# A change to a kernel

A Trainium2 kernel in raw Bass. Each change is traced through the code before it is run; then its result is given, and at the end why.

## The inputs

From the reference program:

~~~python
D_MODEL = 1024
BATCH = 1
SEQ = 128
DEPTH = 1
DEC_BATCH = 1
DEC_SEQ = 512
PAST_LEN = 256
GRID_W = 64
D_MIX = D_MODEL
N_MIXERS = 4
D_GROUP = D_MIX // N_MIXERS
MLSTM_HEADS = 4
MLSTM_DH = D_GROUP // MLSTM_HEADS
MLSTM_CHUNK = 64
GMLP_GROUPS = 4
GMLP_CHUNK = 128
GMLP_DG = D_GROUP // GMLP_GROUPS
POOL_WINDOWS = (2, 4, 8, 16)
POOL_DG = D_GROUP // len(POOL_WINDOWS)
CONV_W = 3
D_FF = 2816
FFN_CONV_W = 3
N_MOD = 6
N_GATE_COLS = 4 * MLSTM_HEADS
D_IN = 4 * D_GROUP + N_GATE_COLS + 2 * D_GROUP + D_GROUP + 3 * D_GROUP
EPS = 1e-6
POS_BASE = 10000.0
kernel_name = "hybrid_mlstm_gmlp_pool_conv_dit_step"
_drawn_inputs = setup_inputs
def setup_inputs(seed: int = 0) -> dict:
    key = jax.random.key(seed)
    ks = jax.random.split(key, 24)
    nrm = lambda k, s: jax.random.normal(k, s, jnp.float32)
    H = MLSTM_HEADS
    fg_base = jnp.linspace(3.0, 6.0, H, dtype=jnp.float32)
    zero_h = jnp.zeros((H,), jnp.float32)
    gate_base = jnp.stack([zero_h, fg_base, zero_h, fg_base], axis=0)
    return {
        "x_prompt": nrm(ks[0], (BATCH, SEQ, D_MODEL)),
        "x_sample": nrm(ks[1], (DEC_BATCH, DEC_SEQ, D_MODEL)),
        "state_C": 0.1 * nrm(ks[2], (DEC_BATCH, DEPTH, 2, H, MLSTM_DH, MLSTM_DH)),
        "state_n": 0.1 * nrm(ks[3], (DEC_BATCH, DEPTH, 2, H, MLSTM_DH)),
        "state_m": 0.5 * nrm(ks[4], (DEC_BATCH, DEPTH, 2, H)),
        "c": nrm(ks[5], (DEC_BATCH, D_MODEL)),
        "c_ctx": nrm(ks[6], (D_MODEL,)),
        "norm_g": 1.0 + 0.1 * nrm(ks[7], (DEPTH, 4, D_MODEL)),
        "ada_w": 0.5 * D_MODEL ** -0.5 * nrm(ks[8], (DEPTH, D_MODEL, N_MOD * D_MODEL)),
        "ada_b": 0.02 * nrm(ks[9], (DEPTH, N_MOD * D_MODEL)),
        "w_in": D_MODEL ** -0.5 * nrm(ks[10], (DEPTH, D_MODEL, D_IN)),
        "gate_b": gate_base[None] + 0.1 * nrm(ks[11], (DEPTH, 4, H)),
        "gmlp_ws": GMLP_CHUNK ** -0.5 * nrm(ks[12], (DEPTH, GMLP_GROUPS, GMLP_CHUNK, GMLP_CHUNK)),
        "gmlp_b": 1.0 + 0.1 * nrm(ks[13], (DEPTH, GMLP_GROUPS, GMLP_CHUNK)),
        "pool_w": POOL_DG ** -0.5 * nrm(ks[14], (DEPTH, len(POOL_WINDOWS), POOL_DG, POOL_DG)),
        "pool_scale": 1.0 + 0.1 * nrm(ks[15], (DEPTH, D_GROUP)),
        "conv_w": CONV_W ** -0.5 * nrm(ks[16], (DEPTH, CONV_W, D_GROUP)),
        "w_out": D_MIX ** -0.5 * nrm(ks[17], (DEPTH, D_MIX, D_MODEL)),
        "ffn_up": D_MODEL ** -0.5 * nrm(ks[18], (DEPTH, D_MODEL, 2 * D_FF)),
        "ffn_conv": FFN_CONV_W ** -0.5 * nrm(ks[19], (DEPTH, FFN_CONV_W, 2 * D_FF)),
        "ffn_down": D_FF ** -0.5 * nrm(ks[20], (DEPTH, D_FF, D_MODEL)),
    }
def setup_inputs(seed=0):
    import zlib
    import numpy as np
    out = dict(_drawn_inputs(seed))
    spreads = {}
    factors = {'state_C': 8.0, 'state_n': 5.874, 'state_m': 8.0, 'gmlp_b': 5.192, 'pool_scale': 6.499}
    for name, (base, spread) in spreads.items():
        noise = np.random.default_rng([zlib.crc32(name.encode()), seed]).standard_normal(out[name].shape)
        drawn = base * np.exp(spread * noise) if base else spread * noise
        out[name] = __import__('jax').numpy.asarray(drawn.astype(out[name].dtype))
    for name, factor in factors.items():
        out[name] = (out[name] * factor).astype(out[name].dtype)
    return out
~~~

## The kernel

This version passes the check below. Parts that the changes do not touch are left out, as marked.

~~~python
from contextlib import ExitStack
import concourse.bass as bass
from concourse import mybir
F32 = mybir.dt.float32
F32R = mybir.dt.float32r
BF16 = mybir.dt.bfloat16
ALU = mybir.AluOpType
ACT = mybir.ActivationFunctionType
P = 128
D = 1024
KC = D // P
TILES = 5
TOK = TILES * P
CTX = P
HALF = TOK // 2
HEADS, DH = 4, 64
DG = 256
D_FF = 2816
FT = D_FF // P
EPS = 1e-6
NEG = -1e30
SLOT = 4 * (DG + 16)
RING = 4
AHEAD = 3
Q0, K0, V0, O0, G0, GU0, GV0, PZ0, CB0, CC0, CX0 = 0, 256, 512, 768, 1024, 1040, 1296, 1552, 1808, 2064, 2320
# ... lines 26 to 42 stand in the diff
MUNITS = [(0, 0), (0, 1), (1, 0), (2, 0), (3, 0), (4, 0), (4, 1), (3, 1), (2, 1), (1, 1)]
OUT_ORDER = [6, 2, 7, 3, 4, 5, 0, 1]
PASS_TILES = [(0, 1, 2), (3, 4)]
# ... lines 46 to 53 left out
PLAN_DOWN = ([("ada", 11), ("k", 0, 0), ("k", 0, 1), ("p2", 11)] + [("k", 0, n) for n in range(2, FT)]
             + [("k", 1, 0), ("epi", 0), ("k", 1, 1), ("epi", 1), ("k", 1, 2), ("epi", 2)]
             + [("k", 1, n) for n in range(3, FT)] + [("epi", 3), ("epi", 4)])
def plan_units():
    units, upto = [], {}
    done_v = done_gv = False
    for s in PLAN:
# ... lines 61 to 67 stand in the diff
            units += [("vg", 0), ("vg", 1)]
            done_v = True
        elif s[0] == "gv" and not done_gv:
            units += [("gv", 0), ("gv", 1)]
            done_gv = True
        upto[s] = len(units)
# ... lines 74 to 88 left out
def plan_pairs(loops):
    readers = {"v": 2, "gf": 2, "ct": 2, "tr": 2}
    nfilled, ndrained, out = [0] * 4, [0] * 4, {}
    def use(key, pair, n):
        out[key] = (pair, nfilled[pair] + 1, ndrained[pair], ndrained[pair] + n)
        nfilled[pair] += 1
# ... lines 95 to 101 stand in the diff
            continue
        use(s, turn % 2, readers.get(s[0], 1))
        turn += 1
# ... lines 105 to 117 left out
def hybrid_trunk_layer(nc, x_prompt, x_sample, state_C, state_n, state_m, c, c_ctx, norm_g, ada_w, ada_b, w_in,
                       gate_b, gmlp_ws, gmlp_b, pool_w, pool_scale, conv_w, w_out, ffn_up, ffn_conv, ffn_down,
                       pos_row, pos_col, pool_edge, y_prompt, y_sample, new_C, new_n, new_m):
    LOOPS = 2 * FT // RING
    assert LOOPS * RING == 2 * FT
    UNITS, UPTO, UP0 = plan_units()
    assert UP0 % RING == 0
    USE = plan_pairs(LOOPS)
# ... lines 126 to 132 stand in the diff
    up_v = ffn_up[0].rearrange("(c p) n -> p c n", p=P)
    down_v = ffn_down[0].rearrange("(c p) n -> p c n", p=P)
    x_tile = [x_prompt[0]] + [x_sample[0, P * i:P * i + P, :] for i in range(TILES - 1)]
    y_tile = [y_prompt[0]] + [y_sample[0, P * i:P * i + P, :] for i in range(TILES - 1)]
    with ExitStack() as ctx:
# ... lines 138 to 146 left out
        def sb(name, shape, dt=F32):
            t, end = at(name, shape, dt, place["at"])
            place["at"] = (end + 31) // 32 * 32
            return t
        def sem(name):
            return ctx.enter_context(nc.semaphore(name))
        Hhi = sb("Hhi", [P, KC, TOK], F32R)
        Hlo = sb("Hlo", [P, KC, TOK], F32R)
        GATE = sb("GATE", [P, 2, D])
        RAW = sb("RAW", [P, RING, SLOT])
# ... lines 157 to 164 stand in the diff
        BCOL = sb("BCOL", [P, 6 * KC])
        SCOL = sb("SCOL", [P, 44])
        FW = sb("FW", [P, 3, 2 * FT])
        AMOD = sb("AMOD", [P, 2, 2, KC])
# ... lines 169 to 174 stand in the diff
        Y = sb("Y", [P, KC, TOK])
        QK = sb("QK", [P, 4, TOK])
        KT = sb("KT", [P, TILES, DG])
        V = sb("V", [P, TILES, DG])
        GV = sb("GV", [P, TILES, DG])
        WST = sb("WST", [P, 4, P])
        HA = sb("HA", [P, 2, TOK])
# ... lines 182 to 189 left out
        CST = sb("CST", [P, 2, 2, 2, P])
# ... lines 191 to 204 left out
        CND = sb("CND", [P, 2, KC])
        base = {}
# ... lines 207 to 212 left out
        POSC, _ = at("POSC", [P, 512], F32, base["QK"])
        POSR, _ = at("POSR", [P, 4, 512], F32, base["QK"] + 2048)
        XN, _ = at("XN", [P, 2, D], F32, base["KT"])
        SMALL, _ = at("SMALL", [44, P], F32, base["GV"])
        BROWS, _ = at("BROWS", [48, P], F32, base["GV"] + 512)
        FROWS, _ = at("FROWS", [44, 3, P], F32, base["GV"] + 1024)
        BSB, _ = at("BSB", [P, 2, P], F32, bg_at)
        CSO, _ = at("CSO", [P, 2, 2, DH], F32, base["Y"])
        BIG1, _ = at("BIG1", [36, TOK - CTX], F32, base["SA"] + 3072)
        WS, _ = at("WS", [P, 4, P], F32, base["GV"] + 2560)
        XS, _ = at("XS", [P, 2, D], F32, base["HA"])
        G2, _ = at("G2", [P, TILES, 2, 64], F32, base["SBb"])
        TMP, _ = at("TMP", [P, TOK], F32, base["SCb"])
# ... lines 226 to 230 left out
        ASLO, _ = at("ASLO", [P, 3, 392], F32R, r3)
# ... lines 232 to 240 left out
        raw_in = [sem(f"raw_in{i}") for i in range(RING)]
        hi_split, lo_split = sem("hi_split"), sem("lo_split")
        ada_used, chunk_used = sem("ada_used"), sem("chunk_used")
        filled = [sem(f"filled{i}") for i in range(4)]
        drained = [sem(f"drained{i}") for i in range(4)]
        consts_in, pool_in = sem("consts_in"), sem("pool_in")
        pos_in, pos_again = sem("pos_in"), sem("pos_again")
# ... lines 248 to 254 stand in the diff
        softplus, rows_ready = sem("softplus"), sem("rows_ready")
        psQ_even, psQ_full = sem("psQ_even"), sem("psQ_full")
        psM_full, psW_full = sem("psM_full"), sem("psW_full")
        psN_full, psC_full = sem("psN_full"), sem("psC_full")
        xe_ready, e_ready, we_ready = sem("xe_ready"), sem("e_ready"), sem("we_ready")
        s_ready, qw_ready, kw_ready = sem("s_ready"), sem("qw_ready"), sem("kw_ready")
        n_read, c_read, states_out = sem("n_read"), sem("c_read"), sem("states_out")
        pads_zero, conv_done, pooled = sem("pads_zero"), sem("conv_done"), sem("pooled")
        y_made, bg_in, bg_used = sem("y_made"), sem("bg_in"), sem("bg_used")
        x2_in, act_hi, act_lo = sem("x2_in"), sem("act_hi"), sem("act_lo")
        y_sq, y_root, x2_new = sem("y_sq"), sem("y_root"), sem("x2_new")
        n_sq, n_root, n_xn, n_lo = sem("n_sq"), sem("n_root"), sem("n_xn"), sem("n_lo")
        up_free, silu_out, ff_out, y_out = sem("up_free"), sem("silu_out"), sem("ff_out"), sem("y_out")
# ... lines 268 to 276 left out
        def cols(g):
            return slice(P * g, P * g + P)
        def wait_filled(eng, key):
            eng.wait_ge(filled[USE[key][0]], USE[key][1])
            return PAIR[USE[key][0]]
        def wait_free(eng, key):
            if USE[key][2]:
                eng.wait_ge(drained[USE[key][0]], USE[key][2])
            return PAIR[USE[key][0]]
        def wait_first_reader(eng, key):
            eng.wait_ge(drained[USE[key][0]], USE[key][2] + 1)
        def wait_copied(eng, key):
            eng.wait_ge(drained[USE[key][0]], USE[key][3])
        def raw_count(n):
            return 16 * sum(2 if UNITS[m][0] == "vg" else 1 for m in range(n % RING, n + 1, RING))
# ... lines 292 to 298 stand in the diff
        def slot_before(n):
            m = n - RING
            while m >= 0 and not is_split(m):
# ... lines 302 to 368 left out
        def _(sp):
            def source(u):
                if u[0] == "ada":
# ... lines 372 to 378 stand in the diff
                    q = u[1]
                    return [(0, 4, DG, win_v[:, 4 * q:4 * q + 4, V0:V0 + DG]),
# ... lines 381 to 383 left out
                return [(0, 1, D, (wout_v if u[0] == "out" else down_v)[:, u[1]:u[1] + 1, :])]
            def wait_raw(n):
                m = n - RING
# ... lines 387 to 393 stand in the diff
                slot = RAW[:, n % RING, :]
                for o, a, b, src in source(UNITS[n]):
                    if UNITS[n][0] == "vg":
# ... lines 397 to 399 left out
                    sp.dma_start(dst, src).then_inc(raw_in[n % RING], 16)
            consts = [(BROWS[:, :], ada_b[0].rearrange("(b n) -> b n", n=P)),
# ... lines 402 to 417 left out
            for s in range(RING):
                wait_raw(UP0 + s)
            with sp.Fori(0, LOOPS) as i:
                for s in range(RING):
                    sp.wait_ge(hi_split, i * RING + (splits_to[UP0] + s - RING + 1))
                    sp.wait_ge(lo_split, i * RING + (splits_to[UP0] + s - RING + 1))
                    col = i * (2 * P) + ((s // 2) * P + (s % 2) * D_FF)
                    sp.dma_start(RAW[:, s, 0:D].rearrange("p (a b) -> p a b", a=KC),
                                 up_v[:, :, bass.ds(col, P)]).then_inc(raw_in[s], 16)
# ... lines 427 to 432 left out
            sp.wait_ge(states_out, 16 * 8)
        @block.gpsimd
        def _(pool):
            made = [0]
            def make(ins):
                made[0] += 1
                ins.then_inc(pool_made, 1)
                pool.wait_ge(pool_made, made[0])
            make(pool.memset(IDENT[:, :], 0.0))
            make(pool.affine_select(out=IDENT[:, :], in_=IDENT[:, :], compare_op=ALU.not_equal, fill=1.0, base=0,
                                    pattern=[[-1, P]], channel_multiplier=1))
            make(pool.memset(ONES[:, :], 1.0))
            make(pool.memset(EPSC[:, :], EPS))
# ... lines 446 to 451 stand in the diff
            make(pool.affine_select(out=MASK[:, 1, :], in_=MASK[:, 1, :], compare_op=ALU.is_ge, fill=NEG, base=0,
                                    pattern=[[-1, P]], channel_multiplier=1))
            for d in range(2):
                for h in range(HEADS):
                    o = DH * (h % 2)
# ... lines 457 to 466 left out
            for d in range(2):
                pool.dma_start(M0[32 * d:32 * d + 4, :], state_m[0, 0, d].unsqueeze(1)).then_inc(pool_in, 16)
                for h in range(HEADS):
                    o = DH * (h % 2)
                    pool.dma_start(CST[o:o + DH, d, h // 2, 0, o:o + DH], state_C[0, 0, d, h]).then_inc(pool_in, 16)
            for w in range(4):
                o = DH * (w % 2)
                pool.dma_start(PWB[o:o + DH, w // 2, o:o + DH], pool_w[0, w]).then_inc(pool_in, 16)
# ... lines 475 to 484 left out
            wait_copied(pool, ("kt", 0))
            wait_copied(pool, ("kt", 1))
# ... lines 487 to 494 left out
            pool.wait_ge(y_made, 2)
            for g in range(TILES):
                pool.dma_start(X2[:, g, :], x_tile[g]).then_inc(x2_in, 16)
            for n in range(2):
                pool.dma_start(POSC[64 * n:64 * n + 64, :], pos_col).then_inc(pos_again, 16)
                pool.dma_start(POSR[64 * n:64 * n + 64, :, :], pos_row[n].partition_broadcast(64)).then_inc(pos_again, 16)
# ... lines 501 to 503 left out
        def _(act):
            n_link = [0]
            def link(ins):
                n_link[0] += 1
                ins.then_inc(alink, 1)
                act.wait_ge(alink, n_link[0])
            def load_x(g):
                act.dma_start(XS[:, g % 2, :], x_tile[g]).then_inc(x_in[g % 2], 16)
            act.dma_start(CND[:, 0, :], c_ctx.rearrange("(p c) -> p c", c=KC)).then_inc(cond_in, 16)
# ... lines 513 to 523 stand in the diff
                    u = split[0]
                    split[0] += 1
                    if not is_split(u):
                        continue
                    act.wait_ge(raw_in[u % RING], raw_count(u))
# ... lines 529 to 548 stand in the diff
            def modulate(k):
                scaled_copy(Y[:, k, 0:CTX], Y[:, k, 0:CTX], 0, 0, k)
# ... lines 551 to 557 stand in the diff
                        act.wait_ge(x_normed, TILES)
                    act.activation(QK[:, i, :].rearrange("p (h n) -> p h n", h=2), halves(t), ACT.Copy,
                                   scale=DH ** -0.5 if kind == "k" else 1.0).then_inc(drained[USE[s][0]], 1)
                elif kind == "v":
                    t = wait_filled(act, s)
                    g0, g1 = 2 * n, min(2 * n + 2, TILES)
                    act.activation(V[:, g0:g1, :], t[:, :].rearrange("p (g n) -> p g n", g=2)[:, 0:g1 - g0, 0:DG],
                                   ACT.Copy).then_inc(drained[USE[s][0]], 1)
                elif kind == "gi":
                    t = wait_filled(act, s)
                    act.activation(AR[:, :], t[0:64, 0:TOK], ACT.Copy).then_inc(drained[USE[s][0]], 1)
                elif kind == "gf":
                    t = wait_filled(act, s)
                    act.activation(LF[:, :], t[0:64, 0:TOK], ACT.Abs).then_inc(drained[USE[s][0]], 1)
                    wait_first_reader(act, s)
                    link(act.activation(LF[:, :], LF[:, :], ACT.Exp, scale=-1.0))
                    act.activation(LF[:, :], LF[:, :], ACT.Ln, bias=ONES[0:64, 0:1]).then_inc(softplus, 1)
                elif kind in ("kt", "gv"):
                    t = wait_filled(act, s)
                    g0, g1 = (0, 4) if n == 0 else (4, 5)
                    act.activation((KT if kind == "kt" else GV)[:, g0:g1, :],
                                   t[:, 0:DG * (g1 - g0)].rearrange("p (g n) -> p g n", n=DG),
                                   ACT.Copy).then_inc(drained[USE[s][0]], 1)
                elif kind == "ct":
                    t = wait_filled(act, s)
                    act.activation(COLS[:, :, 1, :], t[:, 0:TOK].rearrange("p (g k n) -> p g k n", g=TILES, k=2)[:, :, 1, :],
                                   ACT.Exp).then_inc(drained[USE[s][0]], 1)
# ... lines 585 to 614 left out
                elif kind == "pl":
                    t = wait_filled(act, s)
                    for a, b, o in ((0, CTX, 0), (512, 1024, CTX)):
                        last = act.activation(Y[:, 4 + n, o:o + b - a], t[:, a:b], ACT.Copy,
                                              scale=SCOL[:, 38 + n:39 + n])
# ... lines 620 to 655 left out
            def epilogue(stage, g):
# ... lines 657 to 661 left out
                act.activation(STAT[:, i, 1, g:g + 1], STAT[:, i, 0, g:g + 1], ACT.Sqrt, bias=EPSC[:, :],
                               scale=1.0 / D).then_inc(y_root, 1)
            for at_, s in enumerate(PLAN_OUT, len(PLAN)):
# ... lines 665 to 669 left out
                elif s[0] == "nrm":
# ... lines 671 to 675 left out
                    act.activation(STAT[:, 2, 1, g:g + 1], STAT[:, 2, 0, g:g + 1], ACT.Sqrt, bias=EPSC[:, :],
                                   scale=1.0 / D).then_inc(n_root, 1)
# ... lines 678 to 685 left out
            with act.Fori(0, LOOPS) as i:
                for s in range(RING):
# ... lines 688 to 691 left out
                    act.activation(WHI[:, u % RING, 0:D], RAW[:, u % RING, 0:D], ACT.Copy).then_inc(hi_split, 1)
                    pair, f, _, _ = USE[("up", s)]
                    q, r = s // 2, s % 2
                    act.wait_ge(filled[pair], i + f)
# ... lines 696 to 698 left out
                    last.then_inc(drained[pair], 1)
                    if r == 1:
                        act.wait_ge(up_free, i * RING + (RING + s + 1))
                        act.activation(CV[:, q, 1, :], CV[:, q, 1, :], ACT.Silu).then_inc(silu_out, 1)
            split[0] += 2 * FT
            act.wait_ge(ff_out, FT + 1)
# ... lines 705 to 713 left out
        def _(dve):
            n_link = [0]
            def link(ins):
                n_link[0] += 1
                ins.then_inc(vlink, 1)
                dve.wait_ge(vlink, n_link[0])
            split = [0]
            def split_to(n):
                while split[0] < n:
# ... lines 723 to 725 left out
                        continue
                    dve.wait_ge(hi_split, splits_to[u + 1])
                    wait_slot(dve, u)
# ... lines 729 to 745 stand in the diff
                                                    in0=MODC[:, 24 * sub + KC:24 * sub + 2 * KC, group], scalar=1.0,
                                                    in1=SCOL[:, 16 * sub:16 * sub + KC], op0=ALU.add, op1=ALU.mult)
                last.then_inc(mod2 if sub else mod1, 1)
            def shift_scale(s):
                t = wait_filled(dve, s)
                b, n = AD_BLOCKS[s[1]][0], len(AD_BLOCKS[s[1]])
                dve.tensor_tensor(MODC[:, b:b + n, :], t[:, 0:2 * n].rearrange("p (m g) -> p m g", g=2),
                                  BCOL[:, b:b + n].unsqueeze(2).to_broadcast([P, n, 2]), ALU.add)\
                    .then_inc(drained[USE[s][0]], 1)
# ... lines 755 to 800 stand in the diff
                dve.wait_ge(bg_in, 32 * (n + 1))
                c0 = 512 * (p % 2)
                for group in range(2):
                    last = dve.tensor_tensor(GATE[:, group, c0:c0 + 512], t[:, 512 * group:512 * group + 512],
                                             BG[:, 1, :], ALU.add)
                last.then_inc(drained[USE[key][0]], 1)
# ... lines 807 to 812 left out
            def gate_rows():
                dve.wait_ge(softplus, 1)
                link(dve.tensor_tensor(LF[:, :], NM[:, :], LF[:, :], ALU.subtract))
                dve.wait_ge(pool_made, made_all)
# ... lines 817 to 838 left out
                for d, r in ((0, slice(0, 4)), (1, slice(32, 36))):
                    for g in range(TILES):
                        if g:
# ... lines 842 to 844 left out
                            dve.tensor_scalar(WR[r, g, 0, :], NM[r, cols(g)], s1, None, op)
                        t = P * g if d else P * g + P - 1
                        last = dve.tensor_scalar(LF[r, cols(g)], AR[r, cols(g)], NM[r, t:t + 1], None, ALU.add)
                last.then_inc(rows_ready, 1)
            def mix(s):
                kind, n = s
# ... lines 851 to 860 stand in the diff
                    gb = GB[:, :].rearrange("p (d k h) -> p d k h", d=2, k=2)
                    for b, g in enumerate(range(2 * n, min(2 * n + 2, TILES))):
                        last = dve.tensor_tensor(
                            G2[:, g, :, :].rearrange("p k (d x) -> p d k x", d=2)[:, :, :, 0:HEADS],
                            t[:, 512 * b + DG:512 * b + DG + 16].rearrange("p (d k h) -> p d k h", d=2, k=2),
                            gb, ALU.add)
                    last.then_inc(drained[USE[s][0]], 1)
                elif kind == "gf":
                    t = wait_filled(dve, s)
                    wait_first_reader(dve, s)
                    dve.tensor_scalar(NM[:, :], t[0:64, 0:TOK], 0.0, None, ALU.min).then_inc(drained[USE[s][0]], 1)
                    wait_copied(dve, s)
                    gate_rows()
                elif kind == "mx":
                    t = wait_filled(dve, s)
                    dve.tensor_tensor(SA[:, n, 0:TOK].rearrange("p (g n) -> p g n", g=TILES),
                                      t[:, 0:TOK].rearrange("p (g n) -> p g n", g=TILES),
                                      BSB[:, n:n + 1, :].to_broadcast([P, TILES, P]), ALU.add)\
                        .then_inc(drained[USE[s][0]], 1)
                elif kind == "gu":
                    t = wait_filled(dve, s)
                    wait_copied(dve, ("mx", n))
                    dve.tensor_tensor(Y[:, 2 + n, :].rearrange("p (h n) -> p h n", h=2), halves(t),
                                      SA[:, n, 0:TOK].rearrange("p (h n) -> p h n", h=2), ALU.mult)\
                        .then_inc(drained[USE[s][0]], 1)
                    if n == 1:
                        wait_copied(dve, ("gu", 0))
                        wait_copied(dve, s)
                        dve.memset(SA[:, :, :], 0.0).then_inc(pads_zero, 1)
                elif kind == "ct":
                    t = wait_filled(dve, s)
                    wait_first_reader(dve, s)
                    dve.tensor_copy(COLS[:, :, 0, :],
                                    t[:, 0:TOK].rearrange("p (g k n) -> p g k n", g=TILES, k=2)[:, :, 0, :])\
                        .then_inc(drained[USE[s][0]], 1)
# ... lines 896 to 916 left out
                elif kind == "C":
# ... lines 918 to 925 left out
                    dve.tensor_tensor(h_out, num[:, :, 0, :], WE[:, :, 1, :], ALU.mult).then_inc(n_read, 1)
# ... lines 927 to 929 left out
                    if (g, d) in UPD:
# ... lines 931 to 933 left out
                        for h in range(HEADS):
                            o, j = DH * (h % 2), h // 2
                            r = slice(o, o + DH)
                            if g == 0:
                                dve.tensor_copy(CSO[r, d, j, :], upd[r, j, 0, o:o + DH])
                                last = dve.tensor_copy(NS[r, d, j:j + 1], upd[r, j, 1, 0:1])
                            else:
                                last = dve.scalar_tensor_tensor(out=CST[r, d, j, :, o:o + DH],
                                                                in0=CST[r, d, j, :, o:o + DH],
                                                                scalar=WE[r, j, 0, t:t + 1],
# ... lines 944 to 949 stand in the diff
                    for a, b, o in pieces(PC_, PS_):
                        last = dve.tensor_tensor(SA[:, 0, o:o + b - a], t[:, a:b], SA[:, 0, o:o + b - a], ALU.mult)
                    last.then_inc(drained[USE[s][0]], 1)
                    wait_copied(dve, s)
                    w = PADW - 2 * PC_
                    if n:
                        wait_copied(dve, ("cb", 0))
# ... lines 957 to 961 left out
                    dve.scalar_tensor_tensor(out=SBb[:, 0:w], in0=SA[:, 0, PC_ + 1:PC_ + 1 + w],
                                             scalar=SCOL[:, 36 + n:37 + n], in1=SBb[:, 0:w],
                                             op0=ALU.mult, op1=ALU.add).then_inc(conv_done, 1)
                elif kind == "cb":
# ... lines 966 to 968 left out
                    for a, b, o in pieces(0, PS_ - PC_):
                        last = dve.tensor_tensor(Y[:, 6 + n, y0:y0 + b - a], t[:, a:b], SBb[:, o:o + b - a], ALU.mult)
                        y0 += b - a
# ... lines 972 to 982 stand in the diff
                if j:
                    dve.wait_ge(pooled, 1)
                else:
                    wait_copied(dve, ("cb", 1))
                link(dve.tensor_tensor(SBb[:, 1:PADW], z[:, 0:PADW - 1], z[:, 1:PADW], ALU.add))
# ... lines 988 to 1091 left out
            base, per = n_link[0], 2 * RING
            split_base = splits_to[UP0 + AHEAD]
            with dve.Fori(0, LOOPS) as i:
                for s in range(RING):
# ... lines 1096 to 1107 left out
                    for k in (1, 2):
                        dve.wait_ge(vlink, i * per + (base + 2 * s + k))
                        dve.scalar_tensor_tensor(out=CV[:, q, r, :], in0=UP[:, q, r, k:k + AW],
                                                 scalar=FW[:, k, bass.ds(f, 1)], in1=CV[:, q, r, :],
                                                 op0=ALU.mult, op1=ALU.add).then_inc(vlink if k == 1 else up_free, 1)
                    if r == 1:
                        dve.wait_ge(silu_out, i * 2 + (q + 1))
                        dve.tensor_tensor(ACTF[:, bass.ds(i * 2 + q, 1), :], CV[:, q:q + 1, 0, :], CV[:, q:q + 1, 1, :],
                                          ALU.mult).then_inc(ff_out, 1)
# ... lines 1117 to 1131 left out
        def _(pe):
            def ada(key, first):
                t = wait_free(pe, key)
                for q in range(4):
                    u = first + q
                    pe.wait_ge(raw_in[u % RING], raw_count(u))
                    for k in range(2):
                        last = pe.matmul(t[0:2, 0:512], COND[:, 2 * q + k, :], RAW[:, u % RING, 512 * k:512 * k + 512],
                                         start=(q == 0 and k == 0), stop=(q == 3 and k == 1))
                    last.then_inc(ada_used if q < 3 else filled[USE[key][0]], 1)
# ... lines 1142 to 1159 stand in the diff
                for k in range(KC):
                    if wait_h:
                        pe.wait_ge(h_lo, k + 1)
                    for n, (w, h) in enumerate(((WHI, Hhi), (WHI, Hlo), (WLO, Hhi))):
# ... lines 1164 to 1175 left out
            def mix(s):
                kind, n = s
                if kind == "ada":
                    ada(s, UPTO[s] - 4)
                elif kind == "p2":
# ... lines 1181 to 1186 stand in the diff
                    t = PAIR[3]
                    pe.transpose(t[:, 0:44], SMALL[:, :], IDENT[0:44, 0:44])
                    pe.transpose(t[:, 44:92], BROWS[:, :], IDENT[0:48, 0:48])
                    for k in range(3):
# ... lines 1191 to 1193 left out
                    last.then_inc(filled[3], 1)
                elif kind == "xt":
                    pe.wait_ge(x_normed, n + 1)
# ... lines 1197 to 1199 left out
                    last.then_inc(filled[USE[s][0]], 1)
                elif kind in FEATURE:
# ... lines 1202 to 1204 left out
                    channel_tile(t, u % RING, s == ("q", 0)).then_inc(filled[USE[s][0]], 1)
                elif kind == "v":
# ... lines 1207 to 1211 left out
                    last.then_inc(filled[USE[s][0]], 1)
                elif kind == "gv":
# ... lines 1214 to 1218 left out
                    last.then_inc(filled[USE[s][0]], 1)
# ... lines 1220 to 1285 left out
                elif kind == "C":
# ... lines 1287 to 1289 left out
                    if carry:
                        pe.wait_ge(qw_ready, CARRY.index((g, d)) + 1)
                        pe.wait_ge(n0_set, 1)
# ... lines 1293 to 1315 left out
                elif kind == "pl":
                    pe.wait_ge(pooled, n + 1)
                    t = wait_free(pe, s)
# ... lines 1319 to 1325 stand in the diff
                _, half, k = s
                m = chunk_at[(stage,) + s]
                u = chunk_unit[m]
                last_k = (KC if stage == "out" else FT) - 1
                wait_split(pe, u)
                pe.wait_ge(act_lo, m + 1)
                for b, g in enumerate(PASS_TILES[half]):
# ... lines 1333 to 1341 left out
                    if k == last_k:
                        last.then_inc(filled[USE[key][0]], 1)
                if k < last_k:
                    last.then_inc(chunk_used, 1)
            pe.wait_ge(n_read, len(MUNITS))
            for s in PLAN_OUT:
                if s[0] == "k":
                    chunk("out", s)
                elif s[0] == "tr":
# ... lines 1351 to 1356 left out
                    last.then_inc(filled[USE[key][0]], 1)
# ... lines 1358 to 1378 left out
def _shape_tables():
# ... lines 1380 to 1386 left out
    rows = emb((TOK - CTX) // grid_w)
# ... lines 1388 to 1399 left out
def kernel(**inputs):
# ... lines 1401 to 1407 left out
    for name in _INS + list(tables):
        a = _np.ascontiguousarray(inputs[name] if name in inputs else tables[name])
        arrays[f"in_{name}_dram"] = a
        args.append(nc.dram_tensor(f"in_{name}_dram", a.shape, _mybir.dt.from_np(a.dtype), kind="ExternalInput").ap())
    for i, shape in enumerate(_OUTS):
        args.append(nc.dram_tensor(f"out_{i}_dram", shape, _mybir.dt.float32, kind="ExternalOutput").ap())
# ... lines 1414 to 1416 left out
~~~

## The check

Each version is built for the chip and then run in the instruction-level simulator with its race detector on. The run must end, and the outputs must be finite and agree with the reference within bounds. A version can fail by a data race, a semaphore race, a deadlock, NaN or inf, wrong values, a read of memory that it has not written, or a refusal by the build. The simulator fills memory that was never written with NaN and refuses most reads of bytes that still belong to an earlier tile. The race detector takes semaphore waits and drains, with what follows from them, as order. Queue order serves between TensorE's matmuls and transposes, except in the row-tile case below; on another engine it does not order a compute instruction's write after an earlier compute instruction's read, whatever the distance. It also counts as data races, when nothing orders them, two engines on one PSUM bank and 32-partition quadrant, reads included; two matmuls from different row tiles of one tiling mode into one bank and quadrant; and two Pool instructions in which different Q7 cores both read or both write the same 16 partitions, the cores being counted from each operand's start partition. A wait on an engine's compute instruction covers its earlier compute instructions. Most reads of SBUF or PSUM bytes last written under another tensor's name are refused, padding included.

## Change 1, to the kernel above

~~~diff
--- before.py
+++ after.py
@@ -26,17 +26,18 @@
 PADW, PC_, PS_ = 672, 8, 152
 UPW = TOK + 4
 AW = TOK + 2
-HEAD_STEPS = [("ad", 0), ("consts", 0), ("xt", 0), ("xt", 1), ("ad", 1), ("xt", 2), ("ad", 2), ("xt", 3), ("xt", 4),
-              ("ad", 3)]
+HEAD_STEPS = [("ad", 0), ("xs", 0), ("consts", 0), ("rows", 0), ("xs", 1), ("xt", 0), ("ad", 1), ("xs", 2), ("xt", 1),
+              ("rows", 1), ("ad", 2), ("xs", 3), ("xt", 2), ("rows", 2), ("xs", 4), ("xt", 3), ("ad", 3), ("xt", 4),
+              ("rows", 3)]
 MIX_STEPS = [
     ("q", 0), ("q", 1), ("k", 0), ("k", 1), ("v", 0), ("v", 1), ("v", 2), ("kt", 0), ("kt", 1), ("gi", 0), ("gf", 0),
     ("gv", 0), ("gv", 1), ("mx", 0), ("mx", 1), ("gu", 0), ("ct", 0),
-    ("B", 0), ("ad", 4), ("C", 0), ("gu", 1), ("B", 1), ("ad", 5), ("C", 1), ("cc", 0),
-    ("B", 2), ("ad", 6), ("C", 2), ("cx", 0), ("B", 3), ("ad", 7), ("C", 3), ("cb", 0),
-    ("B", 4), ("ad", 8), ("C", 4), ("cc", 1), ("B", 5), ("ad", 9), ("C", 5), ("cx", 1),
-    ("B", 6), ("ad", 10), ("C", 6), ("cb", 1), ("B", 7), ("ad", 11), ("C", 7), ("pz", 0), ("ada", 4),
-    ("B", 8), ("p2", 4), ("C", 8), ("pz", 1), ("pl", 0), ("B", 9), ("o", 0), ("C", 9), ("ada", 5), ("pl", 1),
-    ("o", 1), ("p2", 5)]
+    ("B", 0), ("ad", 4), ("C", 0), ("rows", 4), ("gu", 1), ("B", 1), ("ad", 5), ("C", 1), ("rows", 5), ("cc", 0),
+    ("B", 2), ("ad", 6), ("C", 2), ("rows", 6), ("cx", 0), ("B", 3), ("ad", 7), ("C", 3), ("rows", 7), ("cb", 0),
+    ("B", 4), ("ad", 8), ("C", 4), ("rows", 8), ("cc", 1), ("B", 5), ("ad", 9), ("C", 5), ("rows", 9), ("cx", 1),
+    ("B", 6), ("ad", 10), ("C", 6), ("rows", 10), ("cb", 1), ("B", 7), ("ad", 11), ("C", 7), ("rows", 11), ("pz", 0),
+    ("ada", 4), ("B", 8), ("p2", 4), ("C", 8), ("pz", 1), ("pl", 0), ("B", 9), ("o", 0), ("C", 9), ("ada", 5),
+    ("pl", 1), ("o", 1), ("p2", 5)]
 AD_BLOCKS = [range(4 * i, 4 * i + 4) for i in range(4)] + [range(24 + 2 * i, 26 + 2 * i) for i in range(8)]
 PLAN = HEAD_STEPS + MIX_STEPS
 FEATURE = {"q": Q0, "k": K0, "o": O0, "gu": GU0, "pz": PZ0, "cb": CB0, "cc": CC0, "cx": CX0}
@@ -61,7 +62,7 @@
         if s[0] == "ada":
             units += [("ada", s[1], q) for q in range(4)]
         elif s[0] == "ad":
-            units += [("ad", b) for b in AD_BLOCKS[s[1]]]
+            units += [("ad", s[1], q) for q in range(len(AD_BLOCKS[s[1]]))]
         elif s[0] in FEATURE:
             units.append(("ft", FEATURE[s[0]] + P * s[1]))
         elif s[0] == "v" and not done_v:
@@ -95,7 +96,7 @@
         ndrained[pair] += n
     turn = 0
     for s in PLAN:
-        if s[0] in "BC":
+        if s[0] in ("B", "C", "xs"):
             continue
         if s[0] in ("consts", "xt"):
             use(s, 3 if s[0] == "consts" else 2 + s[1] % 2, 1)
@@ -126,7 +127,7 @@
     NU = len(UNITS)
     NCONST = 16 * 13
     POOL_IN = 16 * 14
-    made_all = 24
+    made_all = 27
     ada_v = ada_w[0].rearrange("(p c) n -> p c n", c=KC)
     win_v = w_in[0].rearrange("(c p) n -> p c n", p=P)
     wout_v = w_out[0].rearrange("(c p) n -> p c n", p=P)
@@ -157,8 +158,9 @@
         WHI = sb("WHI", [P, RING, SLOT], F32R)
         WLO = sb("WLO", [P, RING, SLOT], F32R)
         JUNK = sb("JUNK", [P, D], BF16)
-        MODROW = sb("MODROW", [2, 512])
+        MODROW = sb("MODROW", [4, 512])
         SELG = sb("SELG", [2, 2, P])
+        SELHL = sb("SELHL", [4, 2])
         IDENT = sb("IDENT", [P, P])
         ONES = sb("ONES", [P, P])
         MODC = sb("MODC", [P, 6 * KC, 2])
@@ -169,6 +171,7 @@
         STAT = sb("STAT", [P, 4, 3, TILES])
         EPSC = sb("EPSC", [P, 1])
         COND = sb("COND", [P, KC, 2])
+        CONDHL = sb("CONDHL", [P, 4 * KC + P - 4], F32R)
         bg_at = place["at"]
         BG = sb("BG", [P, 2, 512])
         region = place["at"]
@@ -248,7 +251,8 @@
         x_in = [sem(f"x_in{i}") for i in range(2)]
         pool_made = sem("pool_made")
         vlink, alink = sem("vlink"), sem("alink")
-        cond_in, cond_silu, n0_set = sem("cond_in"), sem("cond_silu"), sem("n0_set")
+        cond_in, cond_silu, cond_split = sem("cond_in"), sem("cond_silu"), sem("cond_split")
+        n0_set = sem("n0_set")
         x_pos, x_sq, x_root, x_normed = sem("x_pos"), sem("x_sq"), sem("x_root"), sem("x_normed")
         h_act, h_dve = sem("h_act"), sem("h_dve")
         mod1, mod2, h_hi, h_lo = sem("mod1"), sem("mod2"), sem("h_hi"), sem("h_lo")
@@ -292,7 +296,7 @@
         def width(n):
             return SLOT if UNITS[n][0] == "vg" else D
         def is_split(n):
-            return UNITS[n][0] not in ("ad", "ada") or 0 <= n - UP0 - 2 * FT < AHEAD
+            return UNITS[n][0] != "ada" or 0 <= n - UP0 - 2 * FT < AHEAD
         splits_to = [sum(is_split(m) for m in range(n)) for n in range(NU + 1)]
         def wait_split(eng, n):
             eng.wait_ge(lo_split, splits_to[n + 1])
@@ -372,7 +376,8 @@
                     _, p, q = u
                     return [(0, 2, 512, ada_v[:, 2 * q:2 * q + 2, 512 * p:512 * p + 512])]
                 if u[0] == "ad":
-                    return [(0, KC, P, ada_v[:, :, P * u[1]:P * u[1] + P])]
+                    b, n = AD_BLOCKS[u[1]][0], len(AD_BLOCKS[u[1]])
+                    return [(0, KC // n, P * n, ada_v[:, KC // n * u[2]:KC // n * (u[2] + 1), P * b:P * (b + n)])]
                 if u[0] == "ft":
                     return [(0, KC, P, win_v[:, :, u[1]:u[1] + P])]
                 if u[0] == "vg":
@@ -387,7 +392,7 @@
                 if m >= 0 and is_split(m):
                     sp.wait_ge(hi_split, splits_to[m + 1])
                     sp.wait_ge(lo_split, splits_to[m + 1])
-                if m >= 0 and UNITS[m][0] in ("ad", "ada"):
+                if m >= 0 and UNITS[m][0] == "ada":
                     sp.wait_ge(release[m][0], release[m][1])
             def load(n):
                 wait_raw(n)
@@ -446,6 +451,17 @@
             make(pool.memset(SELG[:, :, :], 0.0))
             make(pool.affine_select(out=SELG[:, :, :], in_=SELG[:, :, :], compare_op=ALU.not_equal, fill=1.0, base=0,
                                     pattern=[[-1, 2], [0, P]], channel_multiplier=1))
+            make(pool.memset(SELHL[:, :], 1.0))
+            make(pool.affine_select(out=SELHL[:, :], in_=SELHL[:, :], compare_op=ALU.is_ge, fill=0.0, base=0,
+                                    pattern=[[-2, 2]], channel_multiplier=1))
+            make(pool.affine_select(out=SELHL[:, :], in_=SELHL[:, :], compare_op=ALU.is_ge, fill=0.0, base=1,
+                                    pattern=[[2, 2]], channel_multiplier=-1))
+            for g in range(1, TILES):
+                pool.wait_ge(x_in[g % 2], 16 * (g // 2 + 1))
+                if g == 1:
+                    pool.wait_ge(pos_in, 16 * 4)
+                pool.tensor_tensor(XS[:, g % 2, 0:512], XS[:, g % 2, 0:512], POSR[:, g - 1, :], ALU.add)
+                pool.tensor_tensor(XS[:, g % 2, 512:D], XS[:, g % 2, 512:D], POSC[:, :], ALU.add).then_inc(x_pos, 1)
             make(pool.memset(MASK[:, :, :], 0.0))
             make(pool.affine_select(out=MASK[:, 0, :], in_=MASK[:, 0, :], compare_op=ALU.is_ge, fill=NEG, base=0,
                                     pattern=[[1, P]], channel_multiplier=-1))
@@ -513,11 +529,11 @@
             act.dma_start(CND[:, 1, :], c[0].rearrange("(p c) -> p c", c=KC)).then_inc(cond_in, 16)
             load_x(0)
             load_x(1)
+            act.wait_ge(cond_in, 32)
+            act.activation(COND[:, :, :], CND[:, :, :].rearrange("p g c -> p c g"), ACT.Silu).then_inc(cond_silu, 1)
             for n in range(2):
                 act.dma_start(POSC[64 * n:64 * n + 64, :], pos_col).then_inc(pos_in, 16)
                 act.dma_start(POSR[64 * n:64 * n + 64, :, :], pos_row[n].partition_broadcast(64)).then_inc(pos_in, 16)
-            act.wait_ge(cond_in, 32)
-            act.activation(COND[:, :, :], CND[:, :, :].rearrange("p g c -> p c g"), ACT.Silu).then_inc(cond_silu, 1)
             split = [0]
             def split_to(n):
                 while split[0] < n:
@@ -529,20 +545,6 @@
                     wait_slot(act, u)
                     act.activation(WHI[:, u % RING, 0:width(u)], RAW[:, u % RING, 0:width(u)], ACT.Copy)\
                         .then_inc(hi_split, 1)
-            for g in range(TILES):
-                if g == 0:
-                    act.wait_ge(x_in[0], 16)
-                    act.wait_ge(pool_made, 4)
-                else:
-                    act.wait_ge(x_pos, g)
-                act.activation(JUNK[:, :], XS[:, g % 2, :], ACT.Square, accum_out=STAT[:, 0, 0, g:g + 1])\
-                    .then_inc(x_sq, 1)
-                act.wait_ge(x_sq, g + 1)
-                act.activation(STAT[:, 0, 1, g:g + 1], STAT[:, 0, 0, g:g + 1], ACT.Sqrt, bias=EPSC[:, :],
-                               scale=1.0 / D).then_inc(x_root, 1)
-                if g + 2 < TILES:
-                    act.wait_ge(x_normed, g + 1)
-                    load_x(g + 2)
             def scaled_copy(dst, src, sub, group, k):
                 return act.activation(dst, src, ACT.Identity, scale=AMOD[:, sub, group, k:k + 1],
                                       bias=MODC[:, (24 * sub) + k, group:group + 1])
@@ -551,7 +553,21 @@
                 scaled_copy(Y[:, k, CTX:TOK], Y[:, k, CTX:TOK], 0, 1, k).then_inc(h_act, 1)
             def mix(s):
                 kind, n = s
-                if kind in ("q", "k"):
+                if kind == "xs":
+                    if n == 0:
+                        act.wait_ge(x_in[0], 16)
+                        act.wait_ge(pool_made, 4)
+                    else:
+                        act.wait_ge(x_pos, n)
+                    act.activation(JUNK[:, :], XS[:, n % 2, :], ACT.Square, accum_out=STAT[:, 0, 0, n:n + 1])\
+                        .then_inc(x_sq, 1)
+                    act.wait_ge(x_sq, n + 1)
+                    act.activation(STAT[:, 0, 1, n:n + 1], STAT[:, 0, 0, n:n + 1], ACT.Sqrt, bias=EPSC[:, :],
+                                   scale=1.0 / D).then_inc(x_root, 1)
+                    if n + 2 < TILES:
+                        act.wait_ge(x_normed, n + 1)
+                        load_x(n + 2)
+                elif kind in ("q", "k"):
                     t = wait_filled(act, s)
                     i = 2 * (kind == "k") + n
                     if i == 0:
@@ -729,17 +745,13 @@
                     w = width(u)
                     dve.tensor_tensor(WLO[:, u % RING, 0:w], RAW[:, u % RING, 0:w], WHI[:, u % RING, 0:w].bitcast(F32),
                                       ALU.subtract).then_inc(lo_split, 1)
+            link(dve.memset(CONDHL[:, :].bitcast(F32), 0.0))
+            dve.wait_ge(cond_silu, 1)
+            parts = CONDHL[:, 0:4 * KC].rearrange("p (c n) -> p c n", c=KC)
+            link(dve.tensor_copy(parts[:, :, 0:4:2], COND[:, :, :]))
+            dve.tensor_tensor(parts[:, :, 1:4:2], COND[:, :, :], parts[:, :, 0:4:2].bitcast(F32), ALU.subtract)\
+                .then_inc(cond_split, 1)
             dve.memset(G2[:, :, :, :], 0.0)
-            def from_x(g):
-                t = wait_filled(dve, ("xt", g))
-                dve.tensor_copy(Y[:, :, cols(g)], t[:, :].rearrange("p (c n) -> p c n", c=KC))\
-                    .then_inc(drained[USE[("xt", g)][0]], 1)
-            def add_position(g):
-                dve.wait_ge(x_in[g % 2], 16 * (g // 2 + 1))
-                if g == 1:
-                    dve.wait_ge(pos_in, 16 * 4)
-                dve.tensor_tensor(XS[:, g % 2, 0:512], XS[:, g % 2, 0:512], POSR[:, g - 1, :], ALU.add)
-                dve.tensor_tensor(XS[:, g % 2, 512:D], XS[:, g % 2, 512:D], POSC[:, :], ALU.add).then_inc(x_pos, 1)
             def modulation(sub):
                 for group in range(2):
                     last = dve.scalar_tensor_tensor(out=AMOD[:, sub, group, :],
@@ -755,46 +767,15 @@
                 if b + n in (2 * KC, 5 * KC):
                     wait_copied(dve, s)
                     modulation(int(b > 2 * KC))
-            for g in range(TILES):
-                if g == 0:
-                    dve.wait_ge(x_in[0], 16)
-                if g + 1 < TILES:
-                    add_position(g + 1)
-                dve.wait_ge(x_root, g + 1)
-                if g:
-                    dve.wait_ge(x_pos, g)
-                link(dve.reciprocal(STAT[:, 0, 2, g:g + 1], STAT[:, 0, 1, g:g + 1]))
-                if g >= 2:
-                    wait_filled(dve, ("xt", g - 2))
-                dve.tensor_scalar(XN[:, g % 2, :], XS[:, g % 2, :], STAT[:, 0, 2, g:g + 1], None, ALU.mult)\
-                    .then_inc(x_normed, 1)
-                if g == 0:
-                    t = wait_filled(dve, ("consts", 0))
-                    dve.tensor_copy(SCOL[:, :], t[:, 0:44])
-                    dve.tensor_copy(BCOL[:, :], t[:, 44:92])
-                    dve.tensor_copy(FW[:, :, :], t[:, 92:92 + 3 * 44].rearrange("p (k n) -> p k n", k=3))
-                    dve.tensor_copy(WST[:, :, :], t[:, 512:1024].rearrange("p (g n) -> p g n", g=4))\
-                        .then_inc(drained[3], 1)
-                    wait_copied(dve, ("consts", 0))
-                else:
-                    from_x(g - 1)
-                if g < 3:
-                    shift_scale(("ad", g))
-            from_x(TILES - 1)
-            dve.wait_ge(pool_in, POOL_IN)
-            for d in range(2):
-                for h in range(HEADS):
-                    o, j = DH * (h % 2), h // 2
-                    last = dve.tensor_scalar(CST[o:o + DH, d, j, 1, o:o + DH], ONES[o:o + DH, 0:DH],
-                                             SCOL[o:o + DH, 40 + 2 * d + j:41 + 2 * d + j], None, ALU.mult)
-            last.then_inc(n0_set, 1)
             order_p2 = []
-            def ada(key, p):
+            def take_rows(key, rows, width, reader):
                 t = wait_filled(dve, key)
                 if order_p2:
                     wait_filled(dve, order_p2[-1])
-                dve.tensor_copy(MODROW[:, :], t[0:2, 0:512]).then_inc(drained[USE[key][0]], 1)
-                order_p2.append((key[0], "p2", p) if len(key) == 3 else ("p2", p))
+                dve.tensor_copy(MODROW[0:rows, 0:width], t[0:rows, 0:width]).then_inc(drained[USE[key][0]], 1)
+                order_p2.append(reader)
+            def ada(key, p):
+                take_rows(key, 2, 512, key[:-2] + ("p2", p))
             def piece2(key, p):
                 t = wait_filled(dve, key)
                 n = (4, 5, 10, 11).index(p)
@@ -851,10 +832,42 @@
                 if kind == "ada":
                     ada(s, n)
                 elif kind == "ad":
-                    if n > 2:
-                        shift_scale(s)
+                    take_rows(s, 4, P * len(AD_BLOCKS[n]), ("rows", n))
+                elif kind == "rows":
+                    shift_scale(s)
                 elif kind == "p2":
                     piece2(s, n)
+                elif kind == "xs":
+                    if n == 0:
+                        dve.wait_ge(x_in[0], 16)
+                    else:
+                        dve.wait_ge(x_pos, n)
+                    dve.wait_ge(x_root, n + 1)
+                    link(dve.reciprocal(STAT[:, 0, 2, n:n + 1], STAT[:, 0, 1, n:n + 1]))
+                    if n >= 2:
+                        wait_filled(dve, ("xt", n - 2))
+                    dve.tensor_scalar(XN[:, n % 2, :], XS[:, n % 2, :], STAT[:, 0, 2, n:n + 1], None, ALU.mult)\
+                        .then_inc(x_normed, 1)
+                elif kind == "consts":
+                    t = wait_filled(dve, s)
+                    dve.tensor_copy(SCOL[:, :], t[:, 0:44])
+                    dve.tensor_copy(BCOL[:, :], t[:, 44:92])
+                    dve.tensor_copy(FW[:, :, :], t[:, 92:92 + 3 * 44].rearrange("p (k n) -> p k n", k=3))
+                    dve.tensor_copy(WST[:, :, :], t[:, 512:1024].rearrange("p (g n) -> p g n", g=4))\
+                        .then_inc(drained[3], 1)
+                    wait_copied(dve, s)
+                elif kind == "xt":
+                    t = wait_filled(dve, s)
+                    dve.tensor_copy(Y[:, :, cols(n)], t[:, :].rearrange("p (c n) -> p c n", c=KC))\
+                        .then_inc(drained[USE[s][0]], 1)
+                elif kind == "kt" and n == 0:
+                    dve.wait_ge(pool_in, POOL_IN)
+                    for d in range(2):
+                        for h in range(HEADS):
+                            o, j = DH * (h % 2), h // 2
+                            last = dve.tensor_scalar(CST[o:o + DH, d, j, 1, o:o + DH], ONES[o:o + DH, 0:DH],
+                                                     SCOL[o:o + DH, 40 + 2 * d + j:41 + 2 * d + j], None, ALU.mult)
+                    last.then_inc(n0_set, 1)
                 elif kind == "v":
                     t = wait_filled(dve, s)
                     wait_first_reader(dve, s)
@@ -944,6 +957,8 @@
                                                                 in1=upd[r, j, :, o:o + DH], op0=ALU.mult, op1=ALU.add)
                         last.then_inc(c_read, 1)
                         dve.wait_ge(c_read, UPD.index((g, d)) + 1)
+                    if n == len(MUNITS) - 1:
+                        output_gate(0)
                 elif kind == "cx":
                     t = wait_filled(dve, s)
                     wait_copied(dve, ("cc", n))
@@ -972,11 +987,13 @@
                     last.then_inc(drained[USE[s][0]], 1)
                 elif kind == "pz":
                     pool_tile(n)
-                elif kind == "o":
-                    wait_copied(dve, s)
-                    if n == 0:
-                        dve.wait_ge(states_out, 16 * 8)
-                    dve.tensor_tensor(Y[:, n, :], TMP[:, :], HA[:, n, :], ALU.mult).then_inc(y_made, 1)
+                elif kind == "o" and n:
+                    output_gate(n)
+            def output_gate(n):
+                wait_copied(dve, ("o", n))
+                if n == 0:
+                    dve.wait_ge(states_out, 16 * 8)
+                dve.tensor_tensor(Y[:, n, :], TMP[:, :], HA[:, n, :], ALU.mult).then_inc(y_made, 1)
             def pool_tile(j):
                 wait_copied(dve, ("pz", j))
                 z = SA[:, 1, :]
@@ -1142,18 +1159,28 @@
             def shift_scale(s):
                 t = wait_free(pe, s)
                 n = len(AD_BLOCKS[s[1]])
-                for b in range(n):
-                    u = UPTO[s] - n + b
-                    pe.wait_ge(raw_in[u % RING], raw_count(u))
-                    for k in range(KC):
-                        last = pe.matmul(t[:, 2 * b:2 * b + 2], RAW[:, u % RING, cols(k)], COND[:, k, :],
-                                         start=(k == 0), stop=(k == KC - 1))
-                    last.then_inc(ada_used if b < n - 1 else filled[USE[s][0]], 1)
+                w, per = P * n, KC // n
+                for q in range(n):
+                    u = UPTO[s] - n + q
+                    wait_split(pe, u)
+                    for k in range(per):
+                        c = 4 * (per * q + k)
+                        for part in (WHI, WLO):
+                            last = pe.matmul(t[:, 0:w], CONDHL[:, c:c + P], part[:, u % RING, w * k:w * k + w],
+                                             start=(q == 0 and k == 0 and part is WHI),
+                                             stop=(q == n - 1 and k == per - 1 and part is WLO))
+                    last.then_inc(ada_used if q < n - 1 else filled[USE[s][0]], 1)
+            def columns(s):
+                wait_copied(pe, ("ad", s[1]))
+                t = wait_free(pe, s)
+                for m in range(len(AD_BLOCKS[s[1]])):
+                    last = pe.matmul(t[:, 2 * m:2 * m + 2], MODROW[:, cols(m)], SELHL[:, :], start=True, stop=True)
+                last.then_inc(filled[USE[s][0]], 1)
             def piece2(key, row_key):
                 wait_copied(pe, row_key)
                 t = wait_free(pe, key)
                 for group in range(2):
-                    last = pe.matmul(t[:, 512 * group:512 * group + 512], SELG[:, group, :], MODROW[:, :],
+                    last = pe.matmul(t[:, 512 * group:512 * group + 512], SELG[:, group, :], MODROW[0:2, :],
                                      start=True, stop=True)
                 last.then_inc(filled[USE[key][0]], 1)
             def channel_tile(t, n_or_slot, wait_h=False):
@@ -1181,6 +1208,8 @@
                     piece2(s, ("ada", n))
                 elif kind == "ad":
                     shift_scale(s)
+                elif kind == "rows":
+                    columns(s)
                 elif kind == "consts":
                     pe.wait_ge(pool_made, 3)
                     pe.wait_ge(consts_in, NCONST)
@@ -1319,7 +1348,7 @@
                     for a, b, o in ((0, CTX, PC_), (512, 1024, PS_)):
                         last = pe.matmul(t[:, a:b], PWB[:, n, :], SA[:, 1, o:o + b - a], start=True, stop=True)
                     last.then_inc(filled[USE[s][0]], 1)
-            pe.wait_ge(cond_silu, 1)
+            pe.wait_ge(cond_split, 1)
             for s in PLAN:
                 mix(s)
             def chunk(stage, s):
~~~

### Trace

1. The diff, in order:
   - HEAD_STEPS and MIX_STEPS gain "xs" and "rows". "ad" units become row-major pieces. "xs" gets no PSUM pair. `made_all` goes from 24 to 27.
   - MODROW is [4,512]. SELHL [4,2] and CONDHL [128,156] F32R are new, and so is semaphore `cond_split`.
   - "ad" units become split units (WHI/WLO), and `wait_raw` drops their release wait.
   - Pool makes SELHL and adds the positions to XS (`x_pos`).
   - ACT moves the Silu earlier and runs the square/root work in "xs".
   - DVE builds CONDHL, copies 4 rows to MODROW, and moves xs/consts/xt/n0 into `mix`. `output_gate(0)` runs after C 9.
   - PE: "ad" uses CONDHL as stationary operand; `columns` multiplies MODROW by SELHL; piece2 reads `MODROW[0:2, :]`; the first wait is `cond_split`.

2. Shapes of the "ad" product. For s[1]=0, n=4, w=512, per=2: q=0 takes chunks 0,1 and q=3 takes 6,7. For s[1]=11, n=2, w=256, per=4: q=1 takes chunks 4..7. The source slice `KC // n * u[2]` picks the same chunks. The stationary window starts at c=4*chunk, at most 28, and 28+128=156, the width of CONDHL. Output is at most 512 fp32, one bank. Rows 0..3 are hi g0, lo g0, hi g1, lo g1, from `0:4:2` and `1:4:2`. Rows 4..127 hold other chunks or zeros, finite and unread. The shapes agree.

3. CONDHL bytes: memset over all of it, linked; `dve.wait_ge(cond_silu, 1)`; the hi copy is linked before the subtraction that reads it; `cond_split` follows and PE waits for it. COND's Silu is thereby ordered before the PE reads too. Every byte is written under its own name before the first read.

4. Are SELHL's values right? The memset gives 1.0. The first select keeps p - 2j >= 0, the second keeps 1 + 2j - p >= 0. Column 0 has ones at rows 0,1 and column 1 at rows 2,3, which sums hi and lo per group. Values are right.

5. Slots of split "ad" units. DVE and ACT split unit 4 into slot 0 through `wait_slot`, whose release lines are left out; the release table already served "ad" units through `ada_used` and `filled`, and counts per step stay n-1 plus one. RAW slot reuse now waits on `hi_split` and `lo_split` of unit m, which are the only RAW readers for "ad". PE reads WHI and WLO after `wait_split`. This closes on the printed lines.

6. MODROW reuse: `take_rows` waits for the fill of `order_p2[-1]`. For ("ad",1) that is ("rows",0), which precedes it on PE, so the PE read of MODROW is finished before the overwrite. PE's `columns` waits for `wait_copied(("ad", n))`. MODROW is ordered in both directions.

7. The XS cycle. Pool g=1 needs `x_in[1]` 16 and `pos_in` 64, both issued by ACT before its steps. g=2 needs `x_in[0]` 32, issued after `x_normed` 1 from DVE's ("xs",0). g=4 needs `x_in[0]` 48, issued after `x_normed` 3. DVE ("xs",2) waits for the fill of ("xt",0), two steps earlier in PLAN. No cycle appears. POSR and POSC share QK's bytes; ACT's first QK write waits `x_normed` 5, which follows `x_pos` 4.

8. The other SELHL question: what orders Pool's writes before PE's first read? Pool's sequence of makes is IDENT (1, 2), ONES (3), EPSC (4), SELG (5, 6), SELHL (7, 8, 9). So SELHL is complete at `pool_made` 9. The first reader is ("rows",0), fourth in PLAN: `pe.matmul(t[:, 2 * m:2 * m + 2], MODROW[:, cols(m)], SELHL[:, :], start=True, stop=True)`.

9. PE's waits up to there, one by one:
   - `cond_split` 1 rests on DVE's own memset, ACT's Silu and the `cond_in` loads. No Pool instruction is in that chain.
   - ("ad",0): `wait_split` rests on ACT, DVE and SP loads.
   - ("consts",0): `pe.wait_ge(pool_made, 3)` covers IDENT and ONES only; `consts_in` counts the constant loads, printed in SP's list in part.
   - ("rows",0): `wait_copied` of ("ad",0) rests on DVE's `take_rows`, which waits for the PE fill. `wait_free` has count 0, because ("ad",0) took turn 0 and ("rows",0) turn 1, so nothing earlier used its pair.

10. Could a transitive path carry count 9? ACT's ("xs",0) waits `pool_made` 4, short of SELHL, and PE does not wait on `x_normed` before ("xt",0), which comes later. The first `x_pos` user is ("xs",1), placed after ("rows",0). `made_all` is waited on by DVE in `gate_rows`, far into MIX_STEPS. SELG had that later cover, since its first reader ("p2",4) is late; SELHL does not. Pool's makes 7 to 9 and the first matmul of ("rows",0) are thus unordered. The Trainium skill's overview says the engines run in parallel unless a semaphore stands between them. By time Pool would usually have finished, but the check asks for ordering. Only an unseen `consts_in` load issued by Pool after SELHL could change this; the printed list puts the constants on SP.

11. Remaining places. `shift_scale` reads BCOL after the consts step, copied under `wait_copied`. CST's n0 part now sits at ("kt",0), with `pool_in` waited and `n0_set` before PE's C. `output_gate(0)` follows C 9's writes of HA and waits for TMP's copy; the step guard `and n` stops a second call. CONDHL adds 640 padded bytes per partition; the total cannot be formed.

12. Weighing: data path, slots and cycles close. The SELHL read has no covering wait on any schedule, and it comes in the head of the kernel, before any output. The forecast is a data race between Pool's SELHL writes and PE's `columns`.

Verdict before the run: it fails with a data race (chance of passing: 8 in 100).

### Result

The version failed with a data race.

~~~text
RaceCondition: Single-core race (core 0)
READ(SELHL_58) without proper synchronization with prior op WRITE(SELHL_58) which is Pool instruction #14, but this READ is only synchronized with Pool instructions through #8.
Prior Instruction I-595 :  PL TensorScalarAffineSelect wait:S[pool_made]>=8 out=[dt.float32@SELHL_58_set:[[2, 4], [1, 2]]] in=[R[Pool_zero], dt.float32@SELHL_58_set:[[2, 4], [1, 2]]] base=1 pattern=[[2, 2]] channel_multiplier=-1 compare_op=AluOpType.is_ge fill_value=nan  update:S[pool_made]++1
Current Instruction I-3067 :  PE Matmult wait:S[drained0]>=1 out=[dt.float32@PAIR1_set:[[1024, 128], [1, 2]]] in=[dt.float32@SELHL_58_set:[[2, 4], [1, 2]], dt.float32@MODROW_56_set:[[512, 4], [1, 128]]] start_tensor_calc=True stop_tensor_calc=True tile_size=(32, 128) tile_position=(0, 0) 
~~~

## Trying a fix

Step 10 found this fault. The writer, Pool instruction #14, is SELHL's second select, which waits for `pool_made` 8 and makes 9. The reader is PE's I-3067 in `columns`, covered only through Pool #8. Raising the wait in "consts" to 9 orders every SELHL read.

~~~diff
--- before.py
+++ after.py
@@ -1212,5 +1212,5 @@
                     columns(s)
                 elif kind == "consts":
-                    pe.wait_ge(pool_made, 3)
+                    pe.wait_ge(pool_made, 9)
                     pe.wait_ge(consts_in, NCONST)
                     t = PAIR[3]
~~~

The "consts" step precedes ("rows",0) in PE's program, so count 9 covers all three SELHL makes and SELG's too. Pool reaches 9 through its own chained makes, before its first `x_in` wait, so no cycle forms; later increments follow the counted ones. The remaining risk is a second fault behind the race, likely in the left-out slot releases, ACT's schedule or the new buffers' space and bounds. That leaves passing likely, not certain. Chance of passing: 77 in 100.

The patched version passed the check.

The run confirms that a wait for `pool_made` 9 ahead of PE's first SELHL read satisfies the check, and that no second fault stood behind it; the patched version was not run on a chip. The patch cures the fault and keeps the whole change. The "consts" step waited for makes 1 to 3 before, and now also waits for EPSC, SELG and SELHL, which its printed transposes do not read. By the code, a wait for 9 in `columns` ahead of its first matmul would order the same read and leave "consts" as it was; that version was not run.

## Why change 1 failed

The deciding rule is the check's: across engines, semaphore waits and what follows from them are the order. The Trainium skill's big-picture page says the same of the engines, so the hazard exists on a chip too, where a late Pool would give wrong modulation columns. Before the change, count 3 covered IDENT and ONES, and DVE's `made_all` wait in `gate_rows` covered SELG before ("p2", 4).

The trace in hindsight. The forecast was right, and by the real cause: steps 8, 9 and 10 decide the case and hold. Step 5 rested on left-out `wait_slot` and release lines, so its closing sentence, that this closes on the printed lines, was wrong. Step 10 kept an open doubt about a constant load issued by Pool. The failing run settles that doubt: no such load carried the order as far as SELHL. The patched version passed, which settles for the check that slots, MODROW reuse and the `x_in` cycle hold, and that CONDHL fits.

To carry over. When a change adds a constant built by a counted chain on one engine and reads it on another, recount the chain's value at that constant and see that some wait ahead of the first read, direct or through other engines, covers that value.
